# A change to a kernel

A Trainium2 kernel in raw Bass. Each change is traced through the code before it is run; then its result is given, and at the end why.

## The inputs

From the reference program:

~~~python
D_MODEL = 1024
BATCH = 1
SEQ = 128
DEPTH = 2
DEC_BATCH = 1
DEC_SEQ = 256
PAST_LEN = 128
GRID_W = 64
N_MIXERS = 2
N_A_LAYERS = (DEPTH + 1) // 2
N_B_LAYERS = DEPTH // 2
A_HEAD_DIM = 64
A_HEADS = D_MODEL // A_HEAD_DIM
A_KV_HEADS = 4
B_HEAD_DIM = 64
B_HEADS = D_MODEL // (2 * B_HEAD_DIM)
N_EXPERTS = 16
N_GROUPS = 4
EXPERTS_PER_GROUP = N_EXPERTS // N_GROUPS
TOP_K = 2
D_EXPERT = 512
N_MOD = 6
ROPE_THETA = 10000.0
Q_BLOCK = 128
EPS = 1e-6
kernel_name = 'hybrid_diffusion_gqa_diffattn_grouped_moe_step'
_drawn_inputs = setup_inputs
def setup_inputs(seed: int = 0) -> dict:
    key = jax.random.key(seed)
    ks = jax.random.split(key, 32)
    f32 = jnp.float32
    nrm = lambda k, shape, s: jax.random.normal(k, shape, f32) * s
    D = D_MODEL
    return {
        'x_prompt': nrm(ks[0], (BATCH, SEQ, D), 1.0),
        'x_sample': nrm(ks[1], (DEC_BATCH, DEC_SEQ, D), 1.0),
        'cache_k_a': nrm(ks[2], (DEC_BATCH, N_A_LAYERS, PAST_LEN, A_KV_HEADS, A_HEAD_DIM), 1.0),
        'cache_v_a': nrm(ks[3], (DEC_BATCH, N_A_LAYERS, PAST_LEN, A_KV_HEADS, A_HEAD_DIM), 1.0),
        'cache_k_b': nrm(ks[4], (DEC_BATCH, N_B_LAYERS, PAST_LEN, B_HEADS, 2, B_HEAD_DIM), 1.0),
        'cache_v_b': nrm(ks[5], (DEC_BATCH, N_B_LAYERS, PAST_LEN, B_HEADS, 2 * B_HEAD_DIM), 1.0),
        'c': nrm(ks[6], (DEC_BATCH, D), 1.0),
        'c_ctx': nrm(ks[7], (D,), 1.0),
        'w_mod': nrm(ks[8], (DEPTH, D, N_MOD * D), 0.5 * D ** -0.5),
        'b_mod': nrm(ks[9], (DEPTH, N_MOD * D), 0.02),
        'g_attn': 1.0 + nrm(ks[10], (DEPTH, D), 0.02),
        'g_ffn': 1.0 + nrm(ks[11], (DEPTH, D), 0.02),
        'w_qkv_a': nrm(ks[12], (N_A_LAYERS, D, (A_HEADS + 2 * A_KV_HEADS) * A_HEAD_DIM), D ** -0.5),
        'w_o_a': nrm(ks[13], (N_A_LAYERS, A_HEADS * A_HEAD_DIM, D), (A_HEADS * A_HEAD_DIM) ** -0.5),
        'g_q_a': 1.0 + nrm(ks[14], (N_A_LAYERS, A_HEAD_DIM), 0.02),
        'g_k_a': 1.0 + nrm(ks[15], (N_A_LAYERS, A_HEAD_DIM), 0.02),
        'w_qkv_b': nrm(ks[16], (N_B_LAYERS, D, 3 * D), D ** -0.5),
        'w_o_b': nrm(ks[17], (N_B_LAYERS, D, D), D ** -0.5),
        'lam_q1': nrm(ks[18], (N_B_LAYERS, B_HEAD_DIM), 0.1),
        'lam_k1': nrm(ks[19], (N_B_LAYERS, B_HEAD_DIM), 0.1),
        'lam_q2': nrm(ks[20], (N_B_LAYERS, B_HEAD_DIM), 0.1),
        'lam_k2': nrm(ks[21], (N_B_LAYERS, B_HEAD_DIM), 0.1),
        'g_sub_b': 1.0 + nrm(ks[22], (N_B_LAYERS, 2 * B_HEAD_DIM), 0.02),
        'w_router': nrm(ks[23], (D, N_EXPERTS), D ** -0.5),
        'b_router': nrm(ks[24], (N_EXPERTS,), 0.01),
        'w_gate': nrm(ks[25], (DEPTH, N_EXPERTS, D, D_EXPERT), D ** -0.5),
        'w_up': nrm(ks[26], (DEPTH, N_EXPERTS, D, D_EXPERT), D ** -0.5),
        'w_down': nrm(ks[27], (DEPTH, N_EXPERTS, D_EXPERT, D), D_EXPERT ** -0.5),
        'g_final': 1.0 + nrm(ks[28], (D,), 0.02),
    }
def setup_inputs(seed=0):
    import zlib
    import numpy as np
    out = dict(_drawn_inputs(seed))
    spreads = {}
    factors = {'g_attn': 2.943,
     'g_q_a': 8.0,
     'g_k_a': 3.014,
     'lam_q2': 2.893,
     'lam_k2': 2.685,
     'g_sub_b': 25.651,
     'g_final': 7.495,
     'cache_k_a': 8.0,
     'cache_v_a': 8.0,
     'cache_k_b': 8.0,
     'cache_v_b': 8.0}
    for name, (base, spread) in spreads.items():
        noise = np.random.default_rng([zlib.crc32(name.encode()), seed]).standard_normal(out[name].shape)
        drawn = base * np.exp(spread * noise) if base else spread * noise
        out[name] = __import__('jax').numpy.asarray(drawn.astype(out[name].dtype))
    for name, factor in factors.items():
        out[name] = (out[name] * factor).astype(out[name].dtype)
    return out
~~~

## The kernel

This version passes the check below. Parts that the changes do not touch are left out, as marked.

~~~python
from contextlib import ExitStack
import numpy as np
import concourse.bass as bass
from concourse import mybir
F32 = mybir.dt.float32
I32 = mybir.dt.int32
ALU = mybir.AluOpType
ACT = mybir.ActivationFunctionType
X = mybir.AxisListType.X
P = 128
D = 1024
NT = 3
KC = D // P
E = 16
NG = 4
GRID_W = 64
CAP = 64
XT = (2 * NT * P - 1) // CAP
TILES = E + XT
EPS = 1e-6
SLOT = 4096
NSLOT = 6
DEEP = 3
N_MOD = 6
# ... lines 25 to 31 stand in the diff
    c[:, C_UP:C_UP + P] = np.triu(np.ones((P, P)), 1)
    c[:, C_ONE:C_ONE + P] = 1.0
    inv = np.power(np.float32(10000.0), -np.arange(0, 32, 2, dtype=np.float32) / np.float32(32))
    for t in range(2):
        tok = np.arange(P) + P * t
        row = (tok // GRID_W).astype(np.float32)[:, None] * inv
        col = (tok % GRID_W).astype(np.float32)[:, None] * inv
        c[:, C_COS + 64 * t:C_COS + 64 * (t + 1)] = np.concatenate([np.cos(row)] * 2 + [np.cos(col)] * 2, 1)
        c[:, C_SIN + 64 * t:C_SIN + 64 * (t + 1)] = np.concatenate(
            [-np.sin(row), np.sin(row), -np.sin(col), np.sin(col)], 1)
    c[:, C_REVE:C_REVE + E] = E - np.arange(E)
# ... lines 43 to 48 stand in the diff
        def sb(name, shape, dt=F32):
            return ctx.enter_context(nc.sbuf_tensor(name, shape, dt))
        sems = {}
        def S(name):
            if name not in sems:
                sems[name] = ctx.enter_context(nc.semaphore(name))
            return sems[name]
        FIRST = dict(mod_ps=12, mod_sb=12, mod_stored=64, ld_cols=32, ld_gate_attn=32, ld_cache=32, xn_ready=3,
                     xn_turned=6, mod_bias=32, hT_dve=3, hT_act=3, qkv_done=9, qkv_copied=9, qk_ready=3, qk_turned=10, qkT_dve=5,
# ... lines 58 to 67 stand in the diff
        def at(name, l, n):
            if name.endswith("_more"):
# ... lines 70 to 75 stand in the diff
        gate_bc = sb("gate_bc", [P, 2, D])
        cf = sb("cf", [P, C_N])
        modsb = sb("modsb", [P, 12, P])
        cs = sb("cs", [P, KC, 32])
        cvec = sb("cvec", [P, 2, KC])
        gcol = sb("gcol", [P, 2, KC])
        colp = sb("colp", [P, 2, 2, KC])
        a1 = sb("a1", [P, 2, KC])
        wr = sb("wr", [P, KC, E])
        br = sb("br", [P, E])
        gqk = sb("gqk", [P, 2, 64])
        rope_qk = sb("rope_qk", [P, 2, 2, 2, 64])
        gsub = sb("gsub", [P, P])
        small = sb("small", [P, 16])
        ss = sb("ss", [P, 64])
        rs = sb("rs", [P, 64])
        nm = sb("nm", [P, 2, 2])
        sm = sb("sm", [P, 4, 2])
        rsm = sb("rsm", [P, 4, 2])
# ... lines 95 to 100 stand in the diff
        PS = ctx.enter_context(nc.psum_tensor("PS", [P, 8, 512], F32))
        ident = cf[:, C_ID:C_ID + P]
        upper = cf[:, C_UP:C_UP + P]
        ones = cf[:, C_ONE:C_ONE + P]
# ... lines 105 to 108 left out
        hT = r1.rearrange("p (k n) -> p k n", k=KC)
        qT = r1.rearrange("p (k n) -> p k n", k=KC)
# ... lines 111 to 113 left out
        oT = r3.rearrange("p (k n) -> p k n", k=KC)
        v = work[:, W_V:W_V + 4096].rearrange("p (t n) -> p t n", t=4)
        kc = gate_bc[:, 0, :]
        kT = work[:, W_KT:W_KT + 4096].rearrange("p (k n) -> p k n", k=KC)
# ... lines 118 to 126 left out
        hperm = r1.rearrange("p (t n) -> p t n", t=NT)
# ... lines 128 to 131 left out
        W_E, W_S = 3072, 3072 + 3 * SLOT
        xTp = gate_flat[:, 0:1024].rearrange("p (k n) -> p k n", k=KC)
        sg = gate_flat[:, 1024:1536].rearrange("p (b n) -> p b n", b=2)
        hE = gate_flat[:, 1536:2048].rearrange("p (b n) -> p b n", b=2)
        xTx = work[:, W_S:W_S + 512].rearrange("p (k n) -> p k n", k=KC)
        hTt = work[:, W_S + 512:W_S + 1024].rearrange("p (b c n) -> p b c n", b=2, c=2)
        ys = work[:, W_S + 1024:W_S + 2560].rearrange("p (b n) -> p b n", b=3)
        hotp = work[:, W_S + 2560:W_S + 2944].rearrange("p (t n) -> p t n", t=NT)
# ... lines 140 to 146 stand in the diff
        def plan():
            jobs, n = [], 0
            def add(kind, l, j):
                nonlocal n
                jobs.append((kind, l, j, n % NSLOT, n // NSLOT))
# ... lines 152 to 168 left out
        for kind, l, j, s, _u in jobs:
# ... lines 170 to 175 left out
        for n, (kind, l, j) in enumerate(jobs_b):
# ... lines 177 to 179 left out
        w_ready = [S(f"w_ready{s}") for s in range(3 * DEEP)]
# ... lines 181 to 188 left out
        def _(sp):
            freed = [None] * NSLOT
            def load(kind, l, j):
# ... lines 192 to 196 left out
                sp.dma_start(ring[:, s, :].rearrange("p (k n) -> p k n", k=KC), chunk_src(src, j)).then_inc(w_ready[s], 16)
            def expert(l, e, par, before):
                for m, w in enumerate((t_["w_gate"], t_["w_up"], t_["w_down"])):
                    src = w[l, bass.ds(e, 1)]
                    sp.wait_ge(*before(m))
                    if m < 2:
                        sp.dma_start(wE[par][:, m, :],
                                     src.rearrange("a (p k) n -> (a p) (k n)", k=KC)).then_inc(w_ready[3 * par + m], 16)
                    else:
                        sp.dma_start(wE[par][:, m, :].rearrange("p (q n) -> p q n", q=4),
                                     src.rearrange("a (q p) n -> p (a q) n", p=P)).then_inc(w_ready[3 * par + m], 16)
# ... lines 208 to 221 left out
            sp.dma_start(cvec[:, 0, :], t_["c_ctx"].rearrange("(p k) -> p k", k=KC)).then_inc(S("ld_c"), 16)
            sp.dma_start(cvec[:, 1, :], t_["c"][0].rearrange("(p k) -> p k", k=KC)).then_inc(S("ld_c"), 16)
            sp.dma_start(x[:, 0, :], t_["x_prompt"][0]).then_inc(S("ld_x"), 16)
            sp.dma_start(x[:, 1:3, :], t_["x_sample"][0].rearrange("(t p) n -> p t n", p=P)).then_inc(S("ld_x"), 16)
            sp.dma_start(cf[:], t_["consts"]).then_inc(S("ld_const"), 16)
# ... lines 227 to 233 left out
            sp.wait_ge(S("ld_y2"), 32)
# ... lines 235 to 238 left out
        def _(pool):
# ... lines 240 to 245 left out
            for l in range(2):
                pool.dma_start(gcol[:, l, :], t_["g_attn"][l].rearrange("(p k) -> p k", k=KC)).then_inc(S("ld_par"), 16)
# ... lines 248 to 252 left out
            pool.dma_start(wr[:], t_["w_router"].rearrange("(p k) e -> p k e", k=KC)).then_inc(S("ld_par"), 16)
            pool.dma_start(br[:], bc(t_["b_router"])).then_inc(S("ld_par"), 16)
            def mod_store(l, part):
# ... lines 256 to 258 left out
                for vec in range(2):
                    pool.dma_start(mod_d[l, vec].rearrange("(n g c) -> g n c", g=4, c=P)[:, lo:hi, :],
                                   modsb[vec:P:32, lo:hi, :], accum_op=ALU.add).then_inc(S("mod_stored"), 16)
            def mod_cols(l):
                pool.wait_ge(*at("mod_stored", l, 32 if l == 0 else 64))
                for vec in range(2):
                    pool.dma_start(colp[:, vec, :, :],
                                   mod_d[l, vec, 0:2 * D].rearrange("(m p k) -> p m k", m=2, k=KC)).then_inc(S("ld_cols"), 16)
            def row_bc(dst, l, vec, m, sem):
                pool.dma_start(dst, bc(mod_d[l, vec, m * D:(m + 1) * D])).then_inc(S(sem), 16)
# ... lines 269 to 281 left out
            def ffn_rows(l):
                pool.wait_ge(*at("o_done", l, 24))
                for vec in range(2):
                    row_bc(gate_bc[:, vec, :], l, vec, 2, "ld_gate_attn")
                pool.dma_start(gbc, bc(t_["g_ffn"][l])).then_inc(S("ld_rows"), 16)
# ... lines 287 to 299 stand in the diff
                    row_bc(gate_bc[:, vec, :], l, vec, 5, "ld_gate_ffn")
                pool.wait_ge(*at("rows_ready", l, 1))
                pool.wait_ge(*at("y_stored", l, 1))
                for t in range(NT):
                    for k in range(2):
                        pool.indirect_dma_start(yk[:, NT * k + t, :], None, y_d,
                                                bass.IndirectOffsetOnAxis(ap=rti[:, NT * k + t:NT * k + t + 1], axis=0)
                                                ).then_inc(S(f"ld_y{t}"), 16)
            mod_store(0, 0)
            mod_cols(0)
# ... lines 310 to 313 left out
            pool.dma_start(y_d[E * CAP:].rearrange("r n -> (r n)").rearrange("(p c n) -> p c n", p=P, n=512),
                           zero.unsqueeze(1).to_broadcast([P, XT, 512])).then_inc(S("y_cleared"), 16)
            mod_store(1, 0)
# ... lines 317 to 327 stand in the diff
                dst = t_["y_prompt"] if t == 0 else t_["y_sample"][P * (t - 1):P * t, :]
                pool.dma_start(dst, yk[:, t, :]).then_inc(S("y_out"), 16)
            pool.wait_ge(S("y_out"), 16 * NT)
# ... lines 331 to 341 left out
        QK_BANK = (1, 3, 5, 6)
# ... lines 343 to 353 left out
        def _(pe):
            def slot_ready(kind, l, j):
                s, u = place[(kind, l, j)]
                pe.wait_ge(w_ready[s], 16 * (u + 1))
                return s
            def mod_slot(l, j):
# ... lines 360 to 364 left out
                for k in range(KC):
                    for g in range(4):
                        mm = pe.matmul(PS[32 * g:32 * g + 32, 7, 0:P], cs[:, k, :],
                                       ring[:, s, 512 * k + P * g:512 * k + P * (g + 1)], start=(k == 0), stop=(k == KC - 1))
                mm.then_inc(S("mod_ps"), 1)
            def norm_transposes(l, t):
                pe.wait_ge(*at("xn_ready", l, t + 1))
                for half in range(2):
                    g = 2 * t + half
                    for c in range(4):
                        tr = pe.transpose(PS[:, g, P * c:P * (c + 1)], xn[:, t, 4 * half + c::KC], ident)
                    tr.then_inc(S("xn_turned"), 1)
            def project(l, kind, nslots, lhs, ready, then=None):
                for j in range(nslots):
                    s = slot_ready(kind, l, j)
                    for t in range(NT):
# ... lines 381 to 383 left out
                        else:
                            pe.wait_ge(*at(f"{kind}_copied", l, n - NT + 1))
                        for k in range(KC):
                            mm = pe.matmul(PS[:, 2 * t, :], lhs[:, k, P * t:P * (t + 1)], ring[:, s, 512 * k:512 * (k + 1)],
                                           start=(k == 0), stop=(k == KC - 1))
                        mm.then_inc(S(f"{kind}_done"), 1)
                        if then and j == nslots - 1 and t:
                            then(t - 1)
            def hT_ready(l):
                def f(t):
# ... lines 394 to 396 left out
                    pe.wait_ge(*at("hT_dve", l, t + 1))
                    pe.wait_ge(*at("hT_act", l, t + 1))
                return f
            def qk_transposes(l):
                pe.wait_ge(*at("ld_cache", l, 32))
                for n, (what, b, a, cnt) in enumerate(qk_groups(l)):
# ... lines 403 to 410 left out
                    for c in range(cnt):
# ... lines 412 to 416 left out
                        tr = pe.transpose(PS[:, QK_BANK[n % 4], P * c:P * (c + 1)], src, ident)
                    tr.then_inc(S("qk_turned"), 1)
            def scores(l, i):
# ... lines 420 to 428 left out
                for m in range(2):
                    mm = pe.matmul(PS[:, 2 * (i % 2) + m, 0:nk], qT[64 * m:64 * m + 64, pr, P * t:P * (t + 1)],
                                   kT[64 * m:64 * m + 64, pr // 4 if l == 0 else pr, kcols(t)], start=True, stop=True)
                mm.then_inc(S("s_done"), 1)
            def turn_p(l, i):
# ... lines 434 to 440 left out
                for m in range(2 if l == 0 else 1):
                    for c in range(len(blocks_of(t))):
                        tr = pe.transpose(PS[:, pT_bank(l, i, m), P * c:P * (c + 1)], pr_[:, i % 2, m, P * c:P * (c + 1)], ident)
                tr.then_inc(S("p_turned"), 1)
            def times_v(l, i):
# ... lines 446 to 452 left out
                for m in range(2 if l == 0 else 1):
                    for c, b in enumerate(bl):
# ... lines 455 to 459 left out
                        mm = pe.matmul(out, ptt[:, i % 2, m, P * c:P * (c + 1)], vals, start=(c == 0), stop=(c == len(bl) - 1))
                mm.then_inc(S("o_done"), 1)
# ... lines 462 to 472 left out
            def o_transposes(l):
                for g in range(6):
                    t, half = g // 2, g % 2
                    pe.wait_ge(*(at("o_copied", 0, 8 * (t + 1)) if l == 0 else (S("o_ready"), t + 1)))
                    for c in range(4):
                        tr = pe.transpose(PS[:, g, P * c:P * (c + 1)], q[:, t, 4 * half + c::KC], ident)
                    tr.then_inc(S("o_turned"), 1)
# ... lines 480 to 484 left out
            def logits(l, t):
                pe.wait_ge(*at("h_ready", l, t + 1))
                B = (1, 3) if t % 2 == 0 else (5, 7)
                if t == 2:
                    pe.wait_ge(*at("hr_dve", l, 1))
                    pe.wait_ge(*at("hr_act", l, 1))
                for half in range(2):
                    for c in range(4):
                        tr = pe.transpose(PS[:, B[half], P * c:P * (c + 1)],
                                          hperm[:, t, P * (4 * half + c):P * (4 * half + c + 1)], ident)
                    tr.then_inc(S("hr_turned"), 1)
                pe.wait_ge(*at("hr_dve", l, t + 1))
                pe.wait_ge(*at("hr_act", l, t + 1))
                for k in range(KC):
                    mm = pe.matmul(PS[:, 6, E * t:E * (t + 1)], hTr[:, t % 2, k // 4, P * (k % 4):P * (k % 4 + 1)], wr[:, k, :],
                                   start=(k == 0), stop=(k == KC - 1))
                mm.then_inc(S("logits"), 1)
            def ranks(l):
                pe.wait_ge(*at("oh_ready", l, 1))
                pe.matmul(PS[:, 2, 0:48], upper, R(0, 48), start=True, stop=True)
                pe.matmul(PS[:, 2, 64:112], ones, R(0, 48), start=True, stop=True).then_inc(S("ranks"), 1)
            def experts(l):
                base = moe_base[l]
                def tag(b):
                    return "more" if b else "main"
                def pick_pair(nth):
                    pe.wait_ge(*at("one_hot_main", l, nth))
                    for k in range(KC):
                        for t in range(NT):
# ... lines 514 to 538 stand in the diff
                def turn_h(b, nth):
                    pe.wait_ge(*at(f"h_{tag(b)}", l, nth))
# ... lines 541 to 551 stand in the diff
                                           hTt[:, b, f % 2, 64 * (f // 2):64 * (f // 2) + 64],
                                           w[:, 1024 * f + 512 * g:1024 * f + 512 * (g + 1)], start=(f == 0), stop=(f == 3))
                    mm.then_inc(tile_sem(f"down_{tag(b)}", l), 1)
                pick_pair(1)
# ... lines 556 to 588 stand in the diff
                    mod_slot(0, 1)
                    pe.wait_ge(S("ld_const"), 16)
                    for t in range(NT):
                        norm_transposes(0, t)
# ... lines 593 to 604 left out
                project(l, "wo", 2, oT, oT_ready(l), lambda t, l=l: logits(l, t))
                if l == 0:
                    pe.wait_ge(*at("hr_act", 0, 2))
# ... lines 608 to 616 left out
        def _(dve):
            chain = [0]
            def link(ins):
                chain[0] += 1
                ins.then_inc(S("dve_chain"), 1)
                dve.wait_ge(S("dve_chain"), chain[0])
            def done(ins, sem, n):
                sem = S(sem) if isinstance(sem, str) else sem
                ins.then_inc(sem, 1)
                dve.wait_ge(sem, n)
# ... lines 627 to 636 left out
            def cols(l):
                dve.wait_ge(*at("ld_cols", l, 32))
                dve.wait_ge(S("ld_par"), 16 * 11)
                for vec in range(2):
                    ins = dve.scalar_tensor_tensor(a1[:, vec, :], colp[:, vec, 1, :], 1.0, gcol[:, l, :], ALU.add, ALU.mult)
                ins.then_inc(S("a1_ready" if l == 0 else "a1_ready_b"), 1)
                dve.wait_ge(S("a1_ready" if l == 0 else "a1_ready_b"), 1)
            def hT_even(l, t):
# ... lines 645 to 649 left out
                ins.then_inc(S("hT_dve"), 1)
            def rope_tables():
                link(dve.tensor_scalar(gqk[:, 0, :], gqk[:, 0, :], 0.125, None, ALU.mult))
                for w in range(2):
                    for t in range(2):
# ... lines 655 to 659 left out
                        for f in range(2):
                            ins = dve.tensor_tensor(o4[:, :, f, :], s4[:, :, f, :], g4[:, :, 1 - f, :], ALU.mult)
# ... lines 662 to 664 left out
            def rope(dst, nh, cos, sin, end=link):
# ... lines 666 to 670 left out
                for rc in range(2):
                    for f in range(2):
                        sn = sin[:, 32 * rc + 16 * f:32 * rc + 16 * f + 16]
                        ins = dve.tensor_tensor(t5[:, rc::2, f, :], s5[:, rc::2, 1 - f, :],
# ... lines 675 to 750 left out
            def sub_norm(t):
                dve.wait_ge(S("o_squared"), 8 * (t + 1))
                rstd(8, 1.0 / P, 8 * t)
                for h in range(8):
                    ins = dve.scalar_tensor_tensor(q[:, t, P * h:P * (h + 1)], q[:, t, P * h:P * (h + 1)],
# ... lines 756 to 776 left out
            def attn_to_ffn(l):
                dve.wait_ge(*at("ld_gate_attn", l, 32))
                for j in range(2):
                    if j == 1:
                        dve.wait_ge(*at("ld_rows", l, 80))
                        for vec in range(2):
                            ins = dve.scalar_tensor_tensor(sbc[:, vec, 1, :], sbc[:, vec, 1, :], 1.0, gbc, ALU.add, ALU.mult)
                        link(ins)
                    for t in range(NT):
                        n = NT * j + t
                        dve.wait_ge(*at("wo_done", l, n + 1))
                        done(dve.tensor_tensor(tmp2[:, 0:512], PS[:, 2 * t, :], gate_bc[:, min(t, 1), 512 * j:512 * (j + 1)],
                                               ALU.mult), *at("wo_copied", l, n + 1))
                        done(dve.tensor_tensor(x[:, t, 512 * j:512 * (j + 1)], x[:, t, 512 * j:512 * (j + 1)], tmp2[:, 0:512],
# ... lines 791 to 793 left out
            def norm_ffn(l, t):
                dve.wait_ge(*at("sq_ffn", l, t + 1))
                rstd(1, 1.0 / D, t)
                vec = min(t, 1)
                out = hperm[:, t, :].rearrange("p (k a) -> p a k", k=KC)
                link(dve.scalar_tensor_tensor(tmp1[:], x[:, t, :], rs[:, t:t + 1], sbc[:, vec, 1, :], ALU.mult, ALU.mult))
                done(dve.tensor_tensor(out, tmp1.rearrange("p (a k) -> p a k", k=KC),
                                       sbc[:, vec, 0, :].rearrange("p (a k) -> p a k", k=KC), ALU.add), *at("h_ready", l, t + 1))
                dve.wait_ge(*at("hr_turned", l, 2 * t + 1))
                if t == 2:
                    dve.wait_ge(*at("logits", l, 1))
                dve.tensor_copy(hTr[:, t % 2, 0, :], PS[:, 1 if t % 2 == 0 else 5, :]).then_inc(S("hr_dve"), 1)
            def one_hot(out, ranks):
# ... lines 807 to 816 stand in the diff
                sg_, m_ = R(48, 48), R(96, 48)
                p6 = R(144, 72).rearrange("p (g c) -> p g c", g=12)
                t3 = lambda ap, n: ap.rearrange("p (t e) -> p t e", t=n)
                oh1, oh2 = R(216, 48), R(264, 48)
                cand = R(312, 48)
                tot = R(640, 48)
# ... lines 823 to 830 left out
                dve.tensor_tensor(t3(sg_, 3), t3(PS[:, 6, 0:48], 3), br[:].unsqueeze(1).to_broadcast([P, 3, E]),
                                  ALU.add).then_inc(S("lg_ready"), 1)
                dve.wait_ge(*at("sig_ready", l, 1))
# ... lines 834 to 843 left out
                link(dve.tensor_tensor(t3(ing, 3), t3(t0, 3), gm.unsqueeze(2).to_broadcast([P, 3, NG]), ALU.is_equal))
                dve.tensor_scalar(t0, ing, 4.0, -4.0, ALU.mult, ALU.add)
                link(dve.tensor_tensor(t3(m_, 12), s4, ing.unsqueeze(2).to_broadcast([P, 12, 4]), ALU.mult))
                link(dve.tensor_tensor(t3(m_, 12), t3(m_, 12), t0.unsqueeze(2).to_broadcast([P, 12, 4]), ALU.add))
                for k, o in enumerate((oh1, oh2)):
                    vk, ck = vv[:, 3 * k:3 * k + 3], cc[:, 3 * k:3 * k + 3]
                    link(dve.tensor_reduce(vk, t3(m_, 3), X, ALU.max))
                    link(dve.tensor_tensor(t3(cand, 3), t3(m_, 3), vk.unsqueeze(2).to_broadcast([P, 3, E]), ALU.is_equal))
                    link(dve.tensor_tensor(t3(cand, 3), t3(cand, 3),
                                           cf[:, C_REVE:C_REVE + E].unsqueeze(1).to_broadcast([P, 3, E]), ALU.mult))
                    link(dve.tensor_reduce(ck, t3(cand, 3), X, ALU.max))
                    link(dve.tensor_tensor(t3(o, 3), t3(cand, 3), ck.unsqueeze(2).to_broadcast([P, 3, E]), ALU.is_equal))
                    if k == 0:
                        link(dve.scalar_tensor_tensor(m_, o, -8.0, m_, ALU.mult, ALU.add))
                dve.tensor_tensor(oh, oh1, oh2, ALU.add).then_inc(S("oh_ready"), 1)
                dve.wait_ge(*at("ranks", l, 1))
                dve.tensor_copy(rk, PS[:, 2, 0:48])
                link(dve.tensor_copy(tot, PS[:, 2, 64:112]))
                dve.tensor_tensor(rk[:, 16:32], rk[:, 16:32], tot[:, 0:16], ALU.add)
                link(dve.tensor_tensor(c1, tot[:, 0:16], tot[:, 16:32], ALU.add))
# ... lines 864 to 870 stand in the diff
                c16 = cmp_.rearrange("p (e c) -> p e c", e=E)
                link(dve.tensor_tensor(c16, cnt.unsqueeze(2).to_broadcast([P, E, 5]),
                                       thr.unsqueeze(1).to_broadcast([P, E, 5]), ALU.is_gt))
                link(dve.tensor_reduce(pref[:, 16:32], c16, X, ALU.add))
                dve.tensor_copy(nxi[:], pref[:, 16:32]).then_inc(S("nx_ready"), 1)
            def rows(l):
                oh = R(0, 48)
                t3 = lambda ap, n: ap.rearrange("p (t e) -> p t e", t=n)
# ... lines 879 to 884 left out
                thr = cf[:, C_THR:C_THR + 5]
# ... lines 886 to 894 left out
                dve.wait_ge(*at("nx_ready", l, 1))
# ... lines 896 to 905 left out
                link(dve.scalar_tensor_tensor(tl, jj, float(E - 1), bs, ALU.add, ALU.add))
# ... lines 907 to 910 left out
                link(dve.scalar_tensor_tensor(rr, jj, -float(CAP), rr, ALU.mult, ALU.add))
                link(dve.scalar_tensor_tensor(tl, tl, float(CAP), rr, ALU.mult, ALU.add))
                dve.tensor_copy(rti[:], tl).then_inc(S("rows_ready"), 1)
            def experts(l):
# ... lines 915 to 918 left out
                def tag(b):
                    return "more" if b else "main"
                def take_pair(nth):
# ... lines 922 to 930 stand in the diff
                                      ALU.mult).then_inc(tile_sem(f"h_{tag(b)}", l), 1)
                def take_hT(b, nth):
# ... lines 933 to 943 stand in the diff
                            dve.wait_ge(tile_sem("rank_more", l), dve.snap(seen))
                            dve.tensor_scalar(rkx[:], rkx[:], -float(CAP), None, ALU.add).then_inc(tile_sem("rank_more", l), 1)
                            dve.reg_add(seen, seen, 1)
                            dve.wait_ge(tile_sem("rank_more", l), dve.snap(seen))
                            one_hot(hotx.unsqueeze(1), rkx[:].unsqueeze(1)).then_inc(tile_sem("one_hot_more", l), 1)
                            take_further(reg + 1)
                            gated(1, reg + 1)
                            take_hT(1, reg + 1)
                            dve.reg_add(more, more, 1)
                        dve.nop()
# ... lines 954 to 975 stand in the diff
                                              yk[:, t, :], ALU.mult, ALU.add))
                link(dve.tensor_tensor(yk[:, t, :], yk[:, t, :], gate_bc[:, min(t, 1), :], ALU.mult))
                done(dve.tensor_tensor(x[:, t, :], x[:, t, :], yk[:, t, :], ALU.add), *at("x_moe", l, t + 1))
            def last_norm(t):
                dve.wait_ge(S("sq_final"), t + 1)
                rstd(1, 1.0 / D, t)
                dve.scalar_tensor_tensor(yk[:, t, :], x[:, t, :], rs[:, t:t + 1], gfin,
# ... lines 983 to 991 left out
            lam0 = 0.8 - 0.6 * float(np.exp(-0.3))
# ... lines 993 to 1031 left out
        def _(act):
# ... lines 1033 to 1035 left out
            def scale_y(l, t):
                act.wait_ge(*at(f"ld_y{t}", l, 32))
                act.activation(yk[:, t, :], yk[:, t, :], ACT.Identity, scale=small[:, 8 + t:9 + t]).then_inc(S("y_scaled"), 1)
# ... lines 1039 to 1043 left out
            def take_mod(l, j):
# ... lines 1045 to 1047 left out
                act.copy(modsb[:, j, :], PS[:, 7, 0:P]).then_inc(S("mod_sb"), 1)
            def hT_odd(l):
                act.wait_ge(S("a1_ready" if l == 0 else "a1_ready_b"), 1)
                for g in range(1, 6, 2):
# ... lines 1052 to 1057 left out
                    ins.then_inc(S("hT_act"), 1)
# ... lines 1059 to 1138 left out
            def route(l):
                for t in range(NT):
# ... lines 1141 to 1147 left out
                    if t == 2:
                        act.wait_ge(*at("logits", l, 1))
                    act.copy(hTr[:, t % 2, 1, :], PS[:, 3 if t % 2 == 0 else 7, :]).then_inc(S("hr_act"), 1)
                act.wait_ge(*at("lg_ready", l, 1))
                act.activation(R(48, 48), R(48, 48), ACT.Sigmoid).then_inc(S("sig_ready"), 1)
            def experts(l):
                act.wait_ge(*at("nx_ready", l, 1))
# ... lines 1155 to 1157 left out
                HALVES = 32
                act.copy(ss[0:1, 20:21], cf[0:1, 0:1]).then_inc(S("y_main"), 1)
                act.copy(ss[0:1, 21:22], cf[0:1, 0:1]).then_inc(tile_sem("y_more", l), 1)
                act.copy(ss[0:1, 22:23], cf[0:1, 0:1]).then_inc(tile_sem("y_stored_more", l), HALVES)
                def tag(b):
                    return "more" if b else "main"
                def silu(b, nth):
                    act.wait_ge(*at(f"gu_{tag(b)}", l, nth))
                    act.activation(sg[:, b, :], PS[:, 4 * b + 1, 0:256], ACT.Silu).then_inc(tile_sem(f"silu_{tag(b)}", l), 1)
                y_rows = y_d.rearrange("(c s) (g n) -> c g s n", s=CAP, g=2)
                def take_y(b, buf, nth, c, sem):
# ... lines 1169 to 1179 stand in the diff
                            silu(1, reg + 1)
                            act.wait_ge(tile_sem("y_stored_more", l), reg * HALVES + HALVES)
                            take_y(1, 2, reg + 1, reg + E, tile_sem("y_stored_more", l))
                            act.reg_add(more, more, 1)
# ... lines 1184 to 1203 stand in the diff
                    act.wait_ge(*at(f"y_stored{par}", l, HALVES * E // 2))
                act.wait_ge(tile_sem("y_stored_more", l), act.snap(more) * HALVES + HALVES)
                act.copy(ss[0:1, 23:24], cf[0:1, 0:1]).then_inc(S("y_stored"), 1)
# ... lines 1207 to 1268 left out
~~~

## The check

Each version is built for the chip and then run in the instruction-level simulator with its race detector on. The run must end, and the outputs must be finite and agree with the reference within bounds. A version can fail by a data race, a semaphore race, a deadlock, NaN or inf, wrong values, a read of memory that it has not written, or a refusal by the build. The simulator fills memory that was never written with NaN and refuses most reads of bytes that still belong to an earlier tile.

## Change 1, to the kernel above

~~~diff
--- before.py
+++ after.py
@@ -25,7 +25,8 @@
 C_ID, C_UP, C_ONE = 0, 128, 256
 C_COS, C_SIN = 384, 512
 C_REVE, C_REVG, C_THR, C_IOTA = 640, 656, 660, 665
-C_N = C_IOTA + CAP
+C_TOK = C_IOTA + CAP
+C_N = C_TOK + NT
 def shape_constants():
     c = np.zeros((P, C_N), np.float32)
     c[:, C_ID:C_ID + P] = np.eye(P)
@@ -43,6 +44,7 @@
     c[:, C_REVG:C_REVG + NG] = NG - np.arange(NG)
     c[:, C_THR:C_THR + 5] = CAP * np.arange(1, 6)
     c[:, C_IOTA:C_IOTA + CAP] = np.arange(CAP)
+    c[:, C_TOK:C_TOK + NT] = np.arange(P)[:, None] + P * np.arange(NT)
     return c
 def hybrid_step_kernel(nc, t_):
     with ExitStack() as ctx:
@@ -58,10 +60,11 @@
                      qkT_act=5, state_out=32, s_done=24, nm_ready=24, p_ready=24, p_turned=24, pT_act=24, pT_dve=24,
                      o_done=24, o_copied=24, o_ready=3, o_turned=6, oT_dve=3, oT_act=3, wo_done=6, wo_copied=6, x_attn=6,
                      sq_attn=3, sq_ffn=3, ld_rows=80, ld_gate_ffn=32, h_ready=3, hr_turned=6, hr_dve=3,
-                     hr_act=3, logits=3, lg_ready=1, sig_ready=1, oh_ready=1, ranks=1, nx_ready=1, rows_ready=1,
+                     hr_act=3, logits=3, lg_ready=1, sig_ready=1, oh_ready=1, ranks=1, nx_ready=1, ranks_ready=1, rows_ready=1,
                      x_moe=3, y_main=E + 1, y_stored=1, y_stored0=16 * E, y_stored1=16 * E, ld_y0=32, ld_y1=32,
-                     ld_y2=32, y_scaled=3)
-        FIRST |= {f"{x}_main": E // 2 for x in ("rank", "one_hot", "x_picked", "xT")}
+                     ld_y2=32, y_scaled=3, h_stored=48, idx_main=E // 2 - 1, idx_ready=E // 2 - 1,
+                     x_rows=16 * (E // 2 - 1))
+        FIRST |= {f"{x}_main": E // 2 for x in ("one_hot", "x_picked", "xT")}
         FIRST |= {f"{x}_main": E for x in ("gu", "silu", "h", "h_turned", "hT", "down")}
         def tile_sem(name, l):
             return S(f"{name}{l}") if name.endswith("_more") else S(name)
@@ -70,6 +73,7 @@
                 return tile_sem(name, l), n
             return S(name), n + (FIRST[name] if l == 1 else 0)
         mod_d = nc.dram_tensor("mod_scratch", [2, 2, N_MOD * D], F32, kind="Internal").ap()
+        h_d = nc.dram_tensor("h_scratch", [NT * P, D], F32, kind="Internal").ap()
         y_d = nc.dram_tensor("y_scratch", [TILES * CAP, D], F32, kind="Internal").ap()
         ring = sb("ring", [P, NSLOT, SLOT])
         x = sb("x", [P, NT, D])
@@ -95,6 +99,7 @@
         work = sb("work", [P, 19456])
         rti = sb("rti", [P, 6], I32)
         nxi = sb("nxi", [P, E], I32)
+        idxi = sb("idxi", [P, E // 2], I32)
         rkm = sb("rkm", [P, E * NT])
         rkp = sb("rkp", [P, 2 * NT])
         rkx = sb("rkx", [P, NT])
@@ -140,7 +145,9 @@
         hotx = work[:, W_S + 2944:W_S + 3136].rearrange("p (t n) -> p t n", t=NT)
         wE = [ring[:, 0:3, :], ring[:, 3:6, :], work[:, W_E:W_S].rearrange("p (m n) -> p m n", m=3)]
         yk = work[:, 0:6144].rearrange("p (j n) -> p j n", j=6)
-        gfin = modsb[:].rearrange("p a b -> p (a b)")[:, 0:D]
+        gfin = ring[:, 3, 0:D]
+        xrow = modsb[:].rearrange("p a b -> p (a b)")[:, 0:D]
+        xro = modsb[:].rearrange("p a b -> p (a b)")[:, D:D + 512]
         rt = work[:, W_S + 3136:W_S + 4096]
         def R(a, n):
             return rt[:, a:a + n]
@@ -287,13 +294,29 @@
                 for vec in range(2):
                     row_bc(sbc[:, vec, 0, :], l, vec, 3, "ld_rows")
                     row_bc(sbc[:, vec, 1, :], l, vec, 4, "ld_rows")
+            def store_h(l):
+                for t in range(NT):
+                    pool.wait_ge(*at("h_ready", l, t + 1))
+                    pool.dma_start(h_d[P * t:P * (t + 1), :], hperm[:, t, :]).then_inc(S("h_stored"), 16)
+            def gather_x(l, pair):
+                pool.wait_ge(*at("idx_ready", l, pair))
+                pool.wait_ge(*at("x_picked_main", l, pair))
+                pool.indirect_dma_start(xrow, None, h_d,
+                                        bass.IndirectOffsetOnAxis(ap=idxi[:, pair:pair + 1], axis=0)
+                                        ).then_inc(S("x_rows"), 16)
             def moe_dmas(l):
                 if l == 0:
                     mod_store(1, 1)
-                    pool.wait_ge(*at("hT_act", 0, 3))
-                    pool.wait_ge(*at("hT_dve", 0, 3))
-                    mod_cols(1)
                     pool.wait_ge(S("mod_stored"), 128)
+                pool.wait_ge(*at("h_stored", l, 48))
+                for pair in range(1, E // 2):
+                    gather_x(l, pair)
+                    if l == 0 and pair == 1:
+                        pool.wait_ge(*at("hT_act", 0, 3))
+                        pool.wait_ge(*at("hT_dve", 0, 3))
+                        mod_cols(1)
+                if l == 1:
+                    pool.wait_ge(*at("gu_main", 1, E - 2))
                     pool.dma_start(gfin, bc(t_["g_final"])).then_inc(S("ld_gf"), 16)
                 pool.wait_ge(*at("hT_main", l, E))
                 for vec in range(2):
@@ -317,11 +340,13 @@
             pool.wait_ge(*at("mod_stored", 0, 64))
             pool.wait_ge(S("y_cleared"), 16)
             ffn_rows(0)
+            store_h(0)
             moe_dmas(0)
             pool.wait_ge(*at("x_moe", 0, 3))
             cache(1)
             states(1)
             ffn_rows(1)
+            store_h(1)
             moe_dmas(1)
             for t in range(NT):
                 pool.wait_ge(S("y_ready"), t + 1)
@@ -514,25 +539,42 @@
                             mm = pe.matmul(PS[:, 0 if k < 4 else 6, P * (k % 4):P * (k % 4 + 1)], hperm[:, t, P * k:P * (k + 1)],
                                            hotp[:, t, :], start=(t == 0), stop=(t == NT - 1))
                     mm.then_inc(S("x_picked_main"), 1)
+                def index_pair(pair):
+                    pe.wait_ge(*at("one_hot_main", l, pair + 1))
+                    pe.wait_ge(*at("xT_main", l, pair))
+                    for t in range(NT):
+                        mm = pe.matmul(PS[:, 6, 0:1], hotp[:, t, :], cf[:, C_TOK + t:C_TOK + t + 1],
+                                       start=(t == 0), stop=(t == NT - 1))
+                    mm.then_inc(S("idx_main"), 1)
+                def turn_pair(pair):
+                    pe.wait_ge(*at("idx_ready", l, pair))
+                    pe.wait_ge(*at("x_rows", l, 16 * pair))
+                    for k in range(KC):
+                        tr = pe.transpose(PS[:, 0 if k < 4 else 6, P * (k % 4):P * (k % 4 + 1)], xrow[:, P * k:P * (k + 1)], ident)
+                    tr.then_inc(S("x_picked_main"), 1)
                 def pick_further(nth):
                     pe.wait_ge(*at("one_hot_more", l, nth))
-                    for k in range(KC):
-                        for t in range(NT):
-                            mm = pe.matmul(PS[:, 4, CAP * k:CAP * (k + 1)], hperm[:, t, P * k:P * (k + 1)], hotx[:, t, :],
+                    for t in range(NT):
+                        for g in range(2):
+                            mm = pe.matmul(PS[CAP * g:CAP * (g + 1), 4, :], hotx[:, t, :], hperm[:, t, 512 * g:512 * (g + 1)],
                                            start=(t == 0), stop=(t == NT - 1))
                     mm.then_inc(tile_sem("x_picked_more", l), 1)
-                def weights(m, i, r):
-                    s = 3 * (r % DEEP) + m
-                    pe.wait_ge(w_ready[s], 16 * (base[s] + 2 * i + r // DEEP + 1))
-                def gate_up(b, i, r, nth):
-                    pe.wait_ge(*(at("xT_more", l, nth) if b else at("xT_main", l, 3 * i + r // 2 + 1)))
-                    weights(0, i, r)
-                    weights(1, i, r)
-                    w = wE[r % DEEP]
+                    pe.wait_ge(*at("x_row_more", l, nth))
+                    for c in range(4):
+                        tr = pe.transpose(PS[:, 4, P * c:P * (c + 1)], xro[:, P * c:P * (c + 1)], ident)
+                    tr.then_inc(tile_sem("x_turned_more", l), 1)
+                def weights(m, e):
+                    s = 3 * (e % DEEP) + m
+                    pe.wait_ge(w_ready[s], 16 * (base[s] + e // DEEP + 1))
+                def gate_up(b, e, nth):
+                    pe.wait_ge(*(at("xT_more", l, nth) if b else at("xT_main", l, e // 2 + 1)))
+                    weights(0, e)
+                    weights(1, e)
+                    w = wE[e % DEEP]
                     for k in range(KC):
                         for g in range(2):
                             mm = pe.matmul(PS[64 * g:64 * g + 64, 4 * b + 1, :],
-                                           xTx[:, k, :] if b else xTp[:, k, CAP * (r % 2):CAP * (r % 2 + 1)],
+                                           xTx[:, k, :] if b else xTp[:, k, CAP * (e % 2):CAP * (e % 2 + 1)],
                                            w[:, 0:2, 512 * k + 256 * g:512 * k + 256 * (g + 1)],
                                            start=(k == 0), stop=(k == KC - 1))
                     mm.then_inc(tile_sem(f"gu_{tag(b)}", l), 1)
@@ -541,11 +583,11 @@
                     for c in range(2):
                         tr = pe.transpose(PS[:, 4 if b else 2, P * c:P * (c + 1)], hE[:, b, P * c:P * (c + 1)], ident)
                     tr.then_inc(tile_sem(f"h_turned_{tag(b)}", l), 1)
-                def down(b, i, r, nth):
-                    weights(2, i, r)
+                def down(b, e, nth):
+                    weights(2, e)
                     pe.wait_ge(*at(f"hT_{tag(b)}", l, nth))
                     pe.wait_ge(*at(f"y_{tag(b)}", l, nth))
-                    w = wE[r % DEEP][:, 2, :]
+                    w = wE[e % DEEP][:, 2, :]
                     for f in range(4):
                         for g in range(2):
                             mm = pe.matmul(PS[64 * g:64 * g + 64, 4 * b + 3, :],
@@ -556,33 +598,28 @@
                 pe.wait_ge(*at("nx_ready", l, 1))
                 more = pe.alloc_register(f"pe_more{l}")
                 pe.reg_mov(more, 0)
-                def expert(i, r):
-                    e = 6 * i + r
-                    nx = pe.value_load(nxi[0:1, bass.ds(e, 1)], min_val=0, max_val=5)
+                for e in range(E):
+                    nx = pe.value_load(nxi[0:1, e:e + 1], min_val=0, max_val=5)
                     with pe.If(nx > 0):
                         with pe.Fori(0, nx):
                             pe.reg_add(more, more, 1)
                             nth = pe.snap(more)
                             pick_further(nth)
-                            gate_up(1, i, r, nth)
+                            gate_up(1, e, nth)
                             turn_h(1, nth)
-                            down(1, i, r, nth)
+                            down(1, e, nth)
                         pe.nop()
                     with pe.Else():
                         pe.nop()
-                    gate_up(0, i, r, e + 1)
-                    if r % 2 and not (isinstance(e, int) and e == E - 1):
-                        pick_pair(3 * i + (r + 3) // 2)
-                    if not (isinstance(e, int) and e == 0):
-                        down(0, i, r - 1, e)
+                    gate_up(0, e, e + 1)
+                    if e % 2 == 0 and e < E - 2:
+                        index_pair(e // 2 + 1)
+                    if e:
+                        down(0, e - 1, e)
+                    if e % 2 and e < E - 1:
+                        turn_pair((e + 1) // 2)
                     turn_h(0, e + 1)
-                expert(0, 0)
-                with pe.Fori(0, (E - 1) // 6) as i:
-                    for r in range(1, 7):
-                        expert(i, r)
-                for r in range(1 + 6 * ((E - 1) // 6), E):
-                    expert(0, r)
-                down(0, 0, E - 1, E)
+                down(0, E - 1, E)
             for l in range(2):
                 if l == 0:
                     mod_slot(0, 0)
@@ -807,10 +844,8 @@
                 return dve.tensor_tensor(out, cf[:, C_IOTA:C_IOTA + CAP].unsqueeze(1).unsqueeze(1).to_broadcast(out.shape),
                                          ranks.unsqueeze(3).to_broadcast(out.shape), ALU.is_equal)
             def hot_pair(l, i):
-                dve.tensor_copy(rkp[:], rkm[:, bass.ds(2 * NT * i, 2 * NT)]).then_inc(S("rank_main"), 1)
-                dve.wait_ge(*at("rank_main", l, i + 1))
                 one_hot(hotp.rearrange("p t (e n) -> p e t n", e=2),
-                        rkp[:].rearrange("p (e t) -> p e t", e=2)).then_inc(S("one_hot_main"), 1)
+                        rkm[:, 2 * NT * i:2 * NT * (i + 1)].rearrange("p (e t) -> p e t", e=2)).then_inc(S("one_hot_main"), 1)
             def route(l):
                 dve.wait_ge(*at("logits", l, NT))
                 oh = R(0, 48)
@@ -864,7 +899,8 @@
                 dve.tensor_tensor(rk[:, 32:48], rk[:, 32:48], c1, ALU.add)
                 link(dve.tensor_tensor(cnt, c1, tot[:, 32:48], ALU.add))
                 link(dve.scalar_tensor_tensor(tot, rk, 1.0, oh, ALU.add, ALU.mult))
-                link(dve.tensor_scalar(rkm[:].rearrange("p (e t) -> p t e", t=NT), t3(tot, 3), -1.0, None, ALU.add))
+                done(dve.tensor_scalar(rkm[:].rearrange("p (e t) -> p t e", t=NT), t3(tot, 3), -1.0, None, ALU.add),
+                     *at("ranks_ready", l, 1))
                 hot_pair(l, 0)
                 dve.memset(pref, 0.0)
                 thr = cf[:, C_THR:C_THR + 5]
@@ -922,9 +958,15 @@
                     dve.wait_ge(*at("x_picked_main", l, nth))
                     dve.tensor_copy(xTp[:, 0:4, :], PS[:, 0, :].rearrange("p (k n) -> p k n", k=4))
                     dve.tensor_copy(xTp[:, 4:8, :], PS[:, 6, :].rearrange("p (k n) -> p k n", k=4)).then_inc(S("xT_main"), 1)
+                def take_index(pair):
+                    dve.wait_ge(*at("idx_main", l, pair))
+                    dve.tensor_copy(idxi[:, pair:pair + 1], PS[:, 6, 0:1]).then_inc(S("idx_ready"), 1)
                 def take_further(nth):
                     dve.wait_ge(*at("x_picked_more", l, nth))
-                    dve.tensor_copy(xTx, PS[:, 4, :].rearrange("p (k n) -> p k n", k=KC)).then_inc(tile_sem("xT_more", l), 1)
+                    dve.tensor_copy(xro, PS[:, 4, :]).then_inc(tile_sem("x_row_more", l), 1)
+                    dve.wait_ge(*at("x_turned_more", l, nth))
+                    dve.tensor_copy(xTx.rearrange("p (g c) n -> p c g n", g=2),
+                                    PS[:, 4, :].rearrange("p (c g n) -> p c g n", c=4, g=2)).then_inc(tile_sem("xT_more", l), 1)
                 def gated(b, nth):
                     dve.wait_ge(*at(f"silu_{tag(b)}", l, nth))
                     dve.tensor_tensor(hE[:, b, :], sg[:, b, :], PS[:, 4 * b + 1, 256:512],
@@ -933,11 +975,10 @@
                     dve.wait_ge(*at(f"h_turned_{tag(b)}", l, nth))
                     dve.tensor_copy(hTt[:, b],
                                     PS[:, 4 if b else 2, 0:256].rearrange("p (c n) -> p c n", c=2)).then_inc(tile_sem(f"hT_{tag(b)}", l), 1)
-                def expert(i, par, left=2):
-                    e = 2 * i + par
-                    nx = dve.value_load(nxi[0:1, bass.ds(e, 1)], min_val=0, max_val=5)
+                def expert(e):
+                    nx = dve.value_load(nxi[0:1, e:e + 1], min_val=0, max_val=5)
                     with dve.If(nx > 0):
-                        dve.tensor_copy(rkx[:], rkm[:, bass.ds(NT * e, NT)]).then_inc(tile_sem("rank_more", l), 1)
+                        dve.tensor_copy(rkx[:], rkm[:, NT * e:NT * (e + 1)]).then_inc(tile_sem("rank_more", l), 1)
                         dve.reg_add(seen, seen, 1)
                         with dve.Fori(0, nx):
                             reg = dve.snap(more)
@@ -954,22 +995,22 @@
                     with dve.Else():
                         dve.nop()
                     gated(0, e + 1)
-                    if par and left >= 1:
-                        take_pair(i + 2)
-                    if par and left >= 2:
-                        hot_pair(l, i + 2)
+                    pair = e // 2 + 1
+                    if pair < E // 2:
+                        if e % 2 == 0:
+                            take_index(pair)
+                            if pair + 1 < E // 2:
+                                hot_pair(l, pair + 1)
+                        else:
+                            take_pair(pair + 1)
                     take_hT(0, e + 1)
                 take_pair(1)
                 hot_pair(l, 1)
-                expert(0, 0)
+                dve.wait_ge(*at("nx_ready", l, 1))
+                expert(0)
                 rows(l)
-                expert(0, 1)
-                with dve.Fori(1, E // 2 - 2) as i:
-                    expert(i, 0)
-                    expert(i, 1)
-                for i in (E // 2 - 2, E // 2 - 1):
-                    expert(i, 0, E // 2 - 1 - i)
-                    expert(i, 1, E // 2 - 1 - i)
+                for e in range(1, E):
+                    expert(e)
             def combine(l, t):
                 dve.wait_ge(*at("y_scaled", l, t + 1))
                 link(dve.scalar_tensor_tensor(yk[:, t, :], yk[:, NT + t, :], small[:, 11 + t:12 + t],
@@ -1169,11 +1210,12 @@
                     act.wait_ge(*at(f"down_{tag(b)}", l, nth))
                     act.activation(ys[:, buf, :], PS[:, 4 * b + 3, :], ACT.Copy).then_inc(tile_sem(f"y_{tag(b)}", l), 1)
                     act.wait_ge(*at(f"y_{tag(b)}", l, nth + 1))
+                    rows = y_rows[c:c + 1] if isinstance(c, int) else y_rows[bass.ds(c, 1)]
                     for g in range(2):
-                        act.dma_start(y_rows[bass.ds(c, 1), g].rearrange("a s n -> (a s) n"),
+                        act.dma_start(rows[:, g].rearrange("a s n -> (a s) n"),
                                       ys[CAP * g:CAP * (g + 1), buf, :]).then_inc(sem, 16)
                 def further(e):
-                    nx = act.value_load(nxi[0:1, bass.ds(e, 1)], min_val=0, max_val=5)
+                    nx = act.value_load(nxi[0:1, e:e + 1], min_val=0, max_val=5)
                     with act.If(nx > 0):
                         with act.Fori(0, nx):
                             reg = act.snap(more)
@@ -1184,20 +1226,16 @@
                         act.nop()
                     with act.Else():
                         act.nop()
-                def expert(e, par, before=None):
+                def expert(e):
                     further(e)
                     silu(0, e + 1)
-                    if before is not None:
-                        act.wait_ge(*at(f"y_stored{1 - par}", l, HALVES * before))
-                    take_y(0, 1 - par, e, e - 1, S(f"y_stored{1 - par}"))
+                    if e > 2:
+                        act.wait_ge(*at(f"y_stored{1 - e % 2}", l, HALVES * ((e - 1) // 2)))
+                    take_y(0, 1 - e % 2, e, e - 1, S(f"y_stored{1 - e % 2}"))
                 further(0)
                 silu(0, 1)
-                expert(1, 1)
-                expert(2, 0)
-                expert(3, 1, 1)
-                with act.Fori(2, E // 2) as i:
-                    expert(2 * i, 0, i - 1)
-                    expert(2 * i + 1, 1, i)
+                for e in range(1, E):
+                    expert(e)
                 act.wait_ge(*at("y_stored1", l, HALVES * (E // 2 - 1)))
                 take_y(0, 1, E, E - 1, S("y_stored1"))
                 for par in range(2):
~~~

### Trace

1. The hunks in order.
 - Constants: `C_TOK` adds three columns of token numbers to `cf`.
 - Counters: `FIRST` gains `ranks_ready`, `h_stored=48`, `idx_main=7`, `idx_ready=7` and `x_rows=112`; `rank_main` goes.
 - Memory: DRAM `h_d` [384, 1024] and SBUF `idxi` [P, 8] I32 are new. `gfin` moves to `ring[:, 3, 0:D]`. `xrow` takes `modsb` columns 0..1023 and `xro` columns 1024..1535.
 - Pool: `store_h`, `gather_x`, a later `mod_cols(1)` and a later `gfin` load.
 - PE: `index_pair` (bank 6), `turn_pair` (banks 0, 6), a two-stage `pick_further` (bank 4), unrolled experts.
 - DVE: `hot_pair` without `rkp`, `ranks_ready`, `take_index`, a two-stage `take_further`, unrolled experts.
 - ACT: static `take_y` rows, unrolled experts.

2. Index values. `hotp[:, t, :]` is the stationary [128 tokens, 128 slots], and the moving column holds p + 128t. PS[slot, 6, 0] therefore receives the token of that slot, at most 383. An empty slot sums to 0 and gathers row 0, so its y is finite but meaningless. The final gather names rows through `rti`, computed from occupied ranks, so a padding row is not picked. The fp32 PSUM read into int32 SBUF on VectorE is legal.

3. Pair counts. `index_pair` runs at e = 0, 2, ..., 12 for pairs 1..7, matching `idx_main` 7. `take_index` runs for the same pairs, giving `idx_ready` 7. `turn_pair` runs at e = 1, 3, ..., 13, and with `pick_pair(1)` gives `x_picked_main` 8 per layer. `hot_pair` runs for 0 in `route`, 1 before `expert(0)`, and 2..7 after `take_index(1..6)`, giving 8. `take_pair(1)` plus `take_pair(2..8)` gives `xT_main` 8. Gathers number 7, so 112. All match `FIRST`.

4. First trips, layer 0.
 - PE at e=0: `gate_up(0, 0, 1)`; `index_pair(1)` waits `one_hot_main` 2 and `xT_main` 1; `turn_h` waits `h_main` 1.
 - DVE: `take_pair(1)`, `hot_pair(1)`, `gated`, `take_index(1)`, `hot_pair(2)`, `take_hT`.
 - Neither waits on a later act of the other. Pool, at `idx_ready` 1 and `x_picked_main` 1, gathers.
 - PE at e=1: `gate_up`, `down(0, 0, 1)`, `turn_pair(1)` on `x_rows` 16, `turn_h`. DVE then does `gated`, `take_pair(2)`, `take_hT`.
 - Middle trip e=6: `index_pair(4)` waits `one_hot_main` 5, which `hot_pair(4)` supplied at e=4. Last trips: e=14 adds no pair and e=15 turns none. No cycle appears.

5. Is bank 6 collided? `index_pair(p)` waits `xT_main` p, so the former read is finished. `turn_pair(p)` waits `idx_ready` p before overwriting. `take_pair(p+1)` waits `x_picked_main` p+1. The PSUM page of the Trainium skill demands separation per bank and quadrant; these waits supply it. From `hot_pair(2)` on, `hotp` is rewritten only after `idx_main` shows the reads done (`hot_pair(1)` comes after `x_picked_main` 1), and `xTp` only after `x_picked_main`, which follows both prior `gate_up` calls in PE order.

6. `h_d` and `xrow`. Each store waits `h_ready` t+1; all gathers wait `h_stored` 48, the full total of three DMAs. `gather_x(p)` waits `x_picked_main` p, so the prior transposes of `xrow` have ended and only one gather is in flight. `store_h(1)` rewrites `h_d` after Pool passed `hT_main` 16, which lies behind PE's wait for `x_rows` 112. Before the first gather in layer 0, `mod_stored` 128 says every modulation store has landed, so `xrow` is free.

7. Does `xro` have the same protection? It overlaps `modsb` blocks 8..11. DVE writes it in `take_further` after `x_picked_more`, whose chain is `one_hot_more`, `nx_ready` and routing. The `mod_stored` 128 wait stands on Pool. From e=2 on, PE has passed `turn_pair(1)`, which needs `x_rows` 16, itself behind `mod_stored` 128; the chain reaches `xro` there. A further tile of expert 0 or 1 in layer 0 comes earlier, and the printed lines show no such chain. The DMA of `mod_store(1, 1)` reads `modsb[vec:P:32, lo:hi, :]`.
 The conflict needs `lo:hi` to touch blocks 8..11 (line left out) and a count above 64 for expert 0 or 1. The mean count is 768/16 = 48, so this depends on the data. In time, the store is issued around `h_ready` 3 and the long `route` chain comes before the write. DVE lines 915 to 918 are left out and could hold a wait. The suspicion stays open as a possible race.

8. Second-stage layout. `pick_further` writes PS[64g:64g+64, 4, :] from `hperm` columns 512g onward; g=0 and g=1 use different quadrants, so their `start` flags do not clear one another. Transpose c puts column 512g+128c+p at (p, c, g, n). `xTx` viewed as `p c g n` has k = 4g+c, the same column. `x_row_more` and `x_turned_more` order both uses of bank 4. The next further tile reuses `xro` after the former transposes, in PE order.

9. `gfin` in ring slot 3. That slot is wE[1] m=0, used by e = 1, 4, 7, 10, 13. `gu_main` 14 in layer 1 means e=13's gate-up is complete, its further tiles before it. No expert with e%3 = 1 follows, and all gathers were already issued, so this wait does not block them.

10. Unrolled indices. `e // DEEP` equals the former 2i + r//3. ACT's wait at e=3 is 32·1, at e=4 32·1, at e=15 32·7, the old values. `rows[:, g]` has dims c, s, n, as the rearrange expects. `ranks_ready` makes `rkm` complete before `hot_pair(0)`, replacing the copy and `rank_main`. PE expert bodies rise from 10 to 16 per layer, each with a `value_load` and a `snap`; the printed lines do not show the register limit. SBUF growth is small.

11. Delay on Pool: `mod_store(1, 1)` now follows `h_ready` 3. `h_ready` depends on the rows loaded by `ffn_rows(0)`, issued before. `mod_cols(1)` moves behind gather 1, and its consumers belong to layer 1. No printed wait closes a cycle.

12. Weighing. Counts, PSUM order, layout and the gather all close. The riskiest new access is the `xro` write for expert 0 or 1 in layer 0, closed from e=2 on by `pe.wait_ge(*at("x_rows", l, 16 * pair))` and only conditionally open earlier. Register use by the unrolling is a lesser unknown. The forecast is a pass, with a data race as the likeliest failure.

Verdict before the run: it passes the check (chance of passing: 66 in 100).

### Result

The version passed the check. It also gave the right result on a Trainium2 chip.

## Why change 1 passed

A near version failed with a data race:

~~~text
RaceCondition: Single-core race (core 0)
READ(nxi) without proper synchronization with prior op WRITE(nxi) which is DVE instruction #253, but this READ is only synchronized with DVE instructions through #252.
Prior Instruction I-6876 : DVE TensorCopy wait:S[dve_chain]>=58 out=[dt.int32@nxi_set:[[16, 128], [1, 16]]] in=[dt.float32@work_set+19002:[[19456, 128], [1, 16]]]  update:S[nx_ready]++1
Current Instruction I-6884 : DVE TensorLoad out=[R[DVE_tmp_load_nxi_6883]] in=[dt.int32@nxi_set:[[16, 1], [1, 1]]] 
~~~

From that version to this one:

~~~diff
--- before.py
+++ after.py
@@ -1007,4 +1007,5 @@
                 take_pair(1)
                 hot_pair(l, 1)
+                dve.wait_ge(*at("nx_ready", l, 1))
                 expert(0)
                 rows(l)
~~~

The place most easily broken is DVE's first read of `nxi`. `route` writes it with `dve.tensor_copy(nxi[:], pref[:, 16:32]).then_inc(S("nx_ready"), 1)`, and `expert(0)` reads it with `dve.value_load(nxi[0:1, e:e + 1], min_val=0, max_val=5)`. Both are on DVE, but the VectorE page of the Trainium skill says its drain does not make a same-engine read after a write safe.

Change 1 places `dve.wait_ge(*at("nx_ready", l, 1))` before `expert(0)`. The near version lacks exactly that line. Its message names the pair: TensorCopy I-6876, DVE instruction #253, against TensorLoad I-6884, synchronized only through #252. The deciding rule, that such a read needs a wait reaching the write, comes from the message and agrees with that page.

In the kernel before, `hot_pair(l, 1)` came after the write and held `dve.wait_ge(*at("rank_main", l, i + 1))` on a later DVE copy; that wait likely covered the `nxi` write too. The change deletes it. Its `ranks_ready` wait cannot stand in, because it comes before the `nxi` write, and the `nx_ready` wait in `rows(l)` comes after `expert(0)`.

The trace in hindsight. The pass was reached without examining the `nxi` read: no step mentions DVE's added `nx_ready` wait, and step 1's list omits it.

Step 10 is false where it says `ranks_ready` is "replacing the copy and `rank_main`". It only takes the place of the `link` wait that already ordered the `rkm` write. The wait in `hot_pair(l, 1)` also likely ordered the `nxi` write, and `nx_ready` now does that.

Step 12 calls `xro` "the riskiest new access", yet the near run raced on `nxi`.

The recounts hold: 7 gathers give 112, PE bodies go from 10 to 16, and ACT waits 32, 32 and 224.

Step 7 rested on left-out lines. The pass shows no race there in this run, but no printed line shows that experts 0 or 1 had a further tile. The register doubt of step 10 is settled: the build accepted it.

To carry over. When a change deletes a same-engine wait along with the copy it guarded, list every earlier write on that engine that the wait also covered, and check that a later `value_load` of such data is still behind a wait that covers the write, or an explicit drain.
